# A change to a kernel

A Trainium2 kernel in raw Bass. Each change is traced through the code before it is run; then its result is given, and at the end why.

## The inputs

From the reference program:

~~~python
D_MODEL = 1024
BATCH = 1
SEQ = 1024
DEPTH = 1
CHUNK = 64
PLE_DIM = 256
RET_HEADS = 4
RET_QK_DIM = 64
RET_V_DIM = 128
RET_ROT_BASE = 10000.0
ATT_Q_HEADS = 8
ATT_KV_HEADS = 2
ATT_HEAD_DIM = 64
WINDOW = 128
WINDOW_CHUNKS = WINDOW // CHUNK
ROPE_THETA = 500000.0
ROPE_DIM = ATT_HEAD_DIM // 4
D_FF = 2816
CONV_WIDTH = 3
LN_EPS = 1e-5
RMS_EPS = 1e-6
NEG_INF = -1e30
ALPHA = (2.0 * DEPTH) ** 0.25
BETA = (8.0 * DEPTH) ** -0.25
RET_Q_W = RET_HEADS * RET_QK_DIM
RET_V_W = RET_HEADS * RET_V_DIM
ATT_Q_W = ATT_Q_HEADS * ATT_HEAD_DIM
ATT_KV_W = ATT_KV_HEADS * ATT_HEAD_DIM
IN_WIDTHS = (RET_Q_W, RET_Q_W, RET_V_W, RET_V_W, ATT_Q_W, ATT_KV_W, ATT_KV_W)
IN_SCALES = (1.0, 1.0, BETA, 1.0, 1.0, 1.0, BETA)
IN_SPLITS = tuple(int(s) for s in np.cumsum(IN_WIDTHS)[:-1])
IN_COLS = sum(IN_WIDTHS)
MIX_WIDTH = RET_V_W + ATT_Q_W
kernel_name = "hybrid_retention_swa_sink_layer"
_drawn_inputs = setup_inputs
def setup_inputs(seed: int = 0) -> dict:
    key = jax.random.key(seed)
    ks = jax.random.split(key, 16)
    def nrm(k, shape, scale):
        return jax.random.normal(k, shape, jnp.float32) * scale
    x = nrm(ks[0], (BATCH, SEQ, D_MODEL), 1.0)
    p = nrm(ks[1], (DEPTH, BATCH, SEQ, PLE_DIM), 1.0)
    positions = (jax.random.randint(ks[2], (BATCH, 1), 0, 4096, jnp.int32)
                 + jnp.arange(SEQ, dtype=jnp.int32)[None, :])
    col_scale = jnp.concatenate([jnp.full((w,), s, jnp.float32) for w, s in zip(IN_WIDTHS, IN_SCALES)])
    w_in = nrm(ks[3], (DEPTH, D_MODEL, IN_COLS), D_MODEL ** -0.5) * col_scale
    w_out = nrm(ks[4], (DEPTH, MIX_WIDTH, D_MODEL), MIX_WIDTH ** -0.5 * BETA)
    attn_sinks = nrm(ks[5], (DEPTH, ATT_Q_HEADS), 0.5)
    ln1_g = 1.0 + nrm(ks[6], (DEPTH, D_MODEL), 0.02)
    ln1_b = nrm(ks[7], (DEPTH, D_MODEL), 0.02)
    w_up = nrm(ks[8], (DEPTH, D_MODEL, 2 * D_FF), D_MODEL ** -0.5)
    conv_w = nrm(ks[9], (DEPTH, CONV_WIDTH, 2 * D_FF), CONV_WIDTH ** -0.5)
    conv_b = nrm(ks[10], (DEPTH, 2 * D_FF), 0.02)
    w_down = nrm(ks[11], (DEPTH, D_FF, D_MODEL), D_FF ** -0.5 * BETA)
    ln2_g = 1.0 + nrm(ks[12], (DEPTH, D_MODEL), 0.02)
    ln2_b = nrm(ks[13], (DEPTH, D_MODEL), 0.02)
    w_ple_gate = nrm(ks[14], (DEPTH, D_MODEL, D_MODEL), D_MODEL ** -0.5)
    w_ple_proj = nrm(ks[15], (DEPTH, PLE_DIM, D_MODEL), PLE_DIM ** -0.5)
    return {"x": x, "p": p, "positions": positions, "w_in": w_in, "w_out": w_out,
            "attn_sinks": attn_sinks, "ln1_g": ln1_g, "ln1_b": ln1_b, "w_up": w_up,
            "conv_w": conv_w, "conv_b": conv_b, "w_down": w_down, "ln2_g": ln2_g,
            "ln2_b": ln2_b, "w_ple_gate": w_ple_gate, "w_ple_proj": w_ple_proj}
def setup_inputs(seed=0):
    import zlib
    import numpy as np
    out = dict(_drawn_inputs(seed))
    spreads = {}
    factors = {'attn_sinks': 8.0,
     'ln1_g': 2.9,
     'ln1_b': 3.079,
     'conv_b': 7.234,
     'ln2_g': 3.214,
     'ln2_b': 3.055}
    for name, (base, spread) in spreads.items():
        noise = np.random.default_rng([zlib.crc32(name.encode()), seed]).standard_normal(out[name].shape)
        drawn = base * np.exp(spread * noise) if base else spread * noise
        out[name] = __import__('jax').numpy.asarray(drawn.astype(out[name].dtype))
    for name, factor in factors.items():
        out[name] = (out[name] * factor).astype(out[name].dtype)
    return out
~~~

## The kernel

This version passes the check below. Parts that the changes do not touch are left out, as marked.

~~~python
import numpy as np
import concourse.bass as bass
from concourse import mybir
from contextlib import ExitStack
P = 128
TOKENS = 1024
MODEL = 1024
NT = TOKENS // P
NK = MODEL // P
CHUNK = 64
RET_HEADS, RET_QK, RET_V = 4, 64, 128
Q_HEADS, KV_HEADS, HEAD = 8, 2, 64
PLE = 256
FF = 2816
NF = FF // P
PAIRS = NF // 2
# ... lines 17 to 21 left out
W = 512
# ... lines 23 to 26 left out
C_QDEC = C_IDENT + P
C_KDEC = C_QDEC + RET_HEADS
C_SDEC = C_KDEC + RET_HEADS
C_FREQ = C_SDEC + 2
C_MHALF = C_FREQ + NFREQ
# ... lines 32 to 37 stand in the diff
    ALU, ACT, AX = mybir.AluOpType, mybir.ActivationFunctionType, mybir.AxisListType
    ctx = ExitStack()
    with ctx:
        base = nc.sbuf_base + (-nc.sbuf_base) % 64
        def at(name, offset, shape, dt=fp32):
            return nc.alloc_sbuf_tensor_at(name, [P] + list(shape), dt, offset=base + offset)
        KB = 1024
        actT_hi = at("actT_hi", 0, [NK, TOKENS], f32r)
        actT_lo = at("actT_lo", 32 * KB, [NK, TOKENS], f32r)
        RES = 64 * KB
        xT_raw = at("xT_raw", RES, [NK, TOKENS])
        rqk = at("rqk", RES, [NT, 512])
        rvy = at("rvy", RES + 16 * KB, [NT, 512])
        res = at("res", RES, [2, NT, W])
        RNG = 96 * KB
        ring_hi = at("ring_hi", RNG, [RING, W], f32r)
        ring_lo = at("ring_lo", RNG + 24 * KB, [RING, W], f32r)
        down_hi = at("down_hi", RNG, [2, MODEL], f32r)
        down_lo = at("down_lo", RNG + 24 * KB, [2, MODEL], f32r)
        gT_hi = at("gT_hi", RNG + 8 * KB, [2, TOKENS], f32r)
        gT_lo = at("gT_lo", RNG + 32 * KB, [2, TOKENS], f32r)
        up1_hi = at("up1_hi", RNG + 16 * KB, [NK, 256], f32r)
        up1_lo = at("up1_lo", RNG + 40 * KB, [NK, 256], f32r)
        pT_hi = at("pT_hi", RNG, [2, TOKENS], f32r)
        pT_lo = at("pT_lo", RNG + 24 * KB, [2, TOKENS], f32r)
        ple_hi = at("ple_hi", RNG + 8 * KB, [2, MODEL], f32r)
        ple_lo = at("ple_lo", RNG + 32 * KB, [2, MODEL], f32r)
        gw1_hi = at("gw1_hi", RNG + 16 * KB, [4, W], f32r)
        gw1_lo = at("gw1_lo", RNG + 40 * KB, [4, W], f32r)
        RAW = 144 * KB
        w_raw = at("w_raw", RAW, [RAWS, W])
        conv_ab = at("conv_ab", RAW, [2, TOKENS])
        pT_raw = at("pT_raw", RAW, [2, TOKENS])
        sig = at("sig", RAW, [2, W])
        outs = at("outs", RAW + 4 * KB, [2, W])
# ... lines 73 to 79 left out
        MIX = M
# ... lines 81 to 103 left out
        aq = mix("aq", [2, 512])
# ... lines 105 to 109 left out
        gate_raw = at("gate_raw", MIX, [8, W])
        gw0_hi = at("gw0_hi", MIX + 16 * KB, [4, W], f32r)
        gw0_lo = at("gw0_lo", MIX + 24 * KB, [4, W], f32r)
        ple_raw = at("ple_raw", MIX + 32 * KB, [2, MODEL])
# ... lines 114 to 118 left out
        minus_half = cst[:, C_MHALF:C_END]
# ... lines 120 to 134 left out
        vare = small[:, 144:152]
        rstd = small[:, 152:160]
        nbias = small[:, 160:168]
        rsum = small[:, 168:176].rearrange("p (s h) -> p s h", s=2)
        psum = [ctx.enter_context(nc.psum_tensor(f"pair{j}", [P, 2 * W], fp32)) for j in range(4)]
        def bank(b):
            return psum[b // 2][:, (b % 2) * W:(b % 2 + 1) * W]
        def sem(name):
            return ctx.enter_context(nc.semaphore(name))
# ... lines 144 to 150 left out
        gate_in = [sem(f"gate_in{j}") for j in range(8)]
# ... lines 152 to 166 left out
        aqT, aqT_out, a_score, a_max, a_exp, a_prob, a_pT, a_pT_out, a_y = (
            sem(n) for n in ("aqT", "aqT_out", "a_score", "a_max", "a_exp", "a_prob", "a_pT", "a_pT_out", "a_y"))
        a_hi, a_lo, m_T, m_hi, m_lo = (sem(n) for n in ("a_hi", "a_lo", "m_T", "m_hi", "m_lo"))
        n_var, n_rstd, n_bias, n_z, n_gain, n_h, n_T, n_hi, n_lo, n_alpha = (
            sem(n) for n in ("n_var", "n_rstd", "n_bias", "n_z", "n_gain", "n_h", "n_T", "n_hi", "n_lo", "n_alpha"))
# ... lines 172 to 180 stand in the diff
        first_unit = {b: j * NT for j, b in enumerate(BLOCKS)}
        N_ACT_UNITS = 5 * NT
        OUT0, OUT1 = first_unit["out0"], first_unit["out1"]
        def tok(t, n=P):
            return slice(t * P, t * P + n)
        up_hi_t, up_lo_t = (up0_hi, up1_hi), (up0_lo, up1_lo)
        gw_hi_t, gw_lo_t = (gw0_hi, gw1_hi), (gw0_lo, gw1_lo)
        block = ctx.enter_context(nc.Block())
        @block.sync
        def _(sp):
            def weight(n):
                b, k = items[n]
                c = COLS[b]
                if n >= RAWS:
                    sp.wait_ge(w_lo, n - RAWS + 1)
# ... lines 196 to 200 left out
                sp.dma_start(w_raw[:, n % RAWS, 0:c], src).then_inc(w_in_s[n % RAWS], 16)
            def residual(u):
                if u >= 2:
                    sp.wait_ge(res_done, u - 1)
                else:
                    sp.wait_ge(r_gated, NT)
                sp.dma_start(stage[:, u % 2, :], x[tok(u % NT), (u // NT) * W:(u // NT + 1) * W])\
                    .then_inc(xres_in[u % 2], 16)
            for k in range(NK):
                sp.dma_start(xT_raw[:, k, :], xT[k * P:(k + 1) * P, :]).then_inc(xT_in[k], 16)
                weight(k)
                if k == 2:
                    sp.dma_start(cst[:, :], cst_in).then_inc(cst_in_s, 16)
                    sp.dma_start(posi.bitcast(mybir.dt.int32), pos).then_inc(pos_in_s, 16)
                    sp.dma_start(sink, sinks).then_inc(pos_in_s, 16)
                    sp.dma_start(convp[:, :, :], conv).then_inc(conv_in_s, 16)
# ... lines 217 to 226 left out
            sp.wait_ge(a_lo, NT)
            for j in range(2):
                sp.dma_start(gains[:, j, :, :], ln[j].partition_broadcast(P)).then_inc(gains_in, 16)
            residual(NT)
            residual(NT + 1)
            for f in range(2):
                sp.dma_start(up_raw[:, f, :], ff_up[f]).then_inc(up_in[f], 16)
            for u in range(NT + 2, 2 * NT):
                residual(u)
            sp.wait_ge(res_done, 2 * NT)
            for f in range(2):
                sp.dma_start(down_raw[:, f, :], ff_down[f]).then_inc(down_in[f], 16)
            sp.wait_ge(n_h, NT)
            for j in range(2):
                sp.dma_start(gains[:, j, :, :], ln[2 + j].partition_broadcast(P)).then_inc(gains_in, 16)
            with sp.Fori(1, PAIRS) as i:
                for f in range(2):
                    sp.wait_ge(up_lo_s, i * 2 + (f - 1))
                    sp.dma_start(up_raw[:, f, :], ff_up[bass.ds(i * 2 + f, 1), :, :].rearrange("o p n -> (o p) n")).then_inc(up_in[f], 16)
                for f in range(2):
                    sp.wait_ge(dn_lo_s, i * 2 + (f - 1))
                    sp.dma_start(down_raw[:, f, :], ff_down[bass.ds(i * 2 + f, 1), :, :].rearrange("o p n -> (o p) n")).then_inc(down_in[f], 16)
            sp.wait_ge(up_lo_s, 2 * PAIRS)
            for k in range(NK):
                sp.dma_start(gate_raw[:, k, :], w_gate[k * P:(k + 1) * P, 0:W]).then_inc(gate_in[k], 16)
# ... lines 252 to 258 stand in the diff
                sp.wait_ge(gw_lo, k + 1)
# ... lines 260 to 266 stand in the diff
        @block.tensor
        def _(pe):
            mm = nc.tensor.matmul
            def three(dst, a_h, a_l, b_h, b_l, first, last):
                mm(dst, a_h, b_h, start=first, stop=False)
                mm(dst, a_h, b_l, start=False, stop=False)
                return mm(dst, a_l, b_h, start=False, stop=last)
            def product(u, k, dst, n):
# ... lines 275 to 281 stand in the diff
                elif u - 2 < N_ACT_UNITS:
                    pe.wait_ge(taken, u - 1)
                else:
                    pe.wait_ge(res_done, u - 2 - OUT0 + 1)
                for k in range(NK):
# ... lines 287 to 292 stand in the diff
                last.then_inc(dense, 1)
            for k in range(NK):
                pe.wait_ge(x_lo, k + 1)
                pe.wait_ge(w_lo, k + 1)
                for t in range(NT):
                    last = product(t, k, bank(t), k)
# ... lines 299 to 302 left out
            for b in ("v", "akv"):
                for t in range(NT):
                    unit(first_unit[b] + t)
            def transpose(dst, src):
                return nc.tensor.transpose(dst, src, ident)
# ... lines 308 to 314 left out
            def ak_transpose(t):
# ... lines 316 to 318 left out
                transpose(bank(3)[:, 0:P], akv[:, t, 0:P]).then_inc(akT, 1)
# ... lines 320 to 347 left out
            def aq_transpose(t):
                pe.wait_ge(arotq_s, t + 1)
                if t:
                    pe.wait_ge(m_lo, t)
                for c in range(4):
                    last = transpose(bank(2)[:, tok(c)], aq[:, t % 2, tok(c)])
                last.then_inc(aqT, 1)
            def att_scores(t):
# ... lines 356 to 361 left out
                for e in range(2):
                    n = 2 * t + e
                    dst = bank(4 + e).rearrange("p (c g k) -> p c g k", c=2, g=KV_HEADS)
# ... lines 365 to 384 left out
            def att_output(t):
# ... lines 386 to 389 left out
                for e in range(2):
                    pt = probsT[:, e, :, :].rearrange("p (c g) q -> p c g q", c=2)
                    for g in range(KV_HEADS):
                        v = akv[:, t, P + g * HEAD:P + (g + 1) * HEAD] if e else \
                            v_even[:, t, g * HEAD:(g + 1) * HEAD]
                        last = mm(bank(3)[g * HEAD:(g + 1) * HEAD, e * 256:(e + 1) * 256], v, pt[:, :, g, :],
                                  start=True, stop=True)
                last.then_inc(a_y, 1)
            def mix_transpose(t):
                pe.wait_ge(r_gated, t + 1)
                pe.wait_ge(aqT_out, t + 1)
                for h in range(RET_HEADS):
                    last = transpose(bank(2)[:, tok(h)], rvy[:, t, tok(h)])
                last.then_inc(m_T, 1)
            for t in range(NT):
                ret_transpose(t)
                ak_transpose(t)
                unit(first_unit["gate"] + t)
                ret_scores(t)
# ... lines 409 to 420 stand in the diff
                    att_output(s - 3)
                if 1 <= s <= NT:
                    mix_transpose(s - 1)
                if 2 <= s <= NT + 1:
# ... lines 425 to 427 left out
            for t in range(3, NT):
                pe.wait_ge(m_lo, t + 1)
                pe.wait_ge(a_lo, t + 1)
                unit(OUT0 + t)
            def norm_transpose(n):
                t, pair = n % NT, psum[2 + n % 2]
                pe.wait_ge(n_h, n + 1)
                if n >= 2:
                    pe.wait_ge(n_lo, n - 1)
                elif n == 0:
                    pe.wait_ge(a_exp, 2 * NT)
                else:
                    pe.wait_ge(a_pT_out, 2 * NT)
                for k in range(NK):
                    last = transpose(pair[:, tok(k)], res[:, k // 4, t, tok(k % 4)])
                last.then_inc(n_T, 1)
# ... lines 444 to 447 left out
            def up_half(f, part, half):
                w_h, w_l = up_hi_t[f], up_lo_t[f]
                dst = psum[part][:, half * W:(half + 1) * W]
                cols, toks = slice(part * P, (part + 1) * P), slice(half * W, (half + 1) * W)
# ... lines 452 to 455 left out
            def up(f, i):
                pe.wait_ge(up_lo_s, i * 2 + (f + 1))
                for part in range(2):
                    pe.wait_ge(c_done, i * 4 + (2 * f + part - 1))
                    for half in range(2):
                        last = up_half(f, part, half)
                    last.then_inc(u_done, 1)
            pe.wait_ge(up_lo_s, 1)
            pe.wait_ge(n_lo, 4)
            pe.wait_ge(res_done, 2 * NT)
            up_half(0, 0, 0)
            norm_transpose(NT - 2)
            up_half(0, 1, 0)
            norm_transpose(NT - 1)
            pe.wait_ge(n_lo, NT)
            up_half(0, 0, 1).then_inc(u_done, 1)
            up_half(0, 1, 1).then_inc(u_done, 1)
            pe.wait_ge(up_lo_s, 2)
            for part in range(2):
                pe.wait_ge(c_done, part + 1)
# ... lines 476 to 494 stand in the diff
            with pe.Fori(2, PAIRS) as i:
# ... lines 496 to 530 stand in the diff
            def copy(dst, src):
                return A(dst, src, ACT.Copy)
            def used(n):
                b, k = divmod(n, NK)
# ... lines 535 to 538 left out
            def weight_hi(n):
# ... lines 540 to 543 left out
                copy(ring_hi[:, n % RING, 0:c], w_raw[:, n % RAWS, 0:c]).then_inc(w_hi, 1)
# ... lines 545 to 548 left out
            def take(u, dst, func=ACT.Copy):
                act.wait_ge(dense, u + 1)
                c = COLS[items[u][0]]
                A(dst, bank(u if u < NT else u % 2)[:, 0:c], func).then_inc(taken, 1)
            for k in range(NK):
                act.wait_ge(xT_in[k], 16)
                copy(actT_hi[:, k, :], xT_raw[:, k, :]).then_inc(x_hi, 1)
# ... lines 556 to 561 left out
            A(trig[:, 1, :, :], trig[:, 1, :, :], ACT.Sin).then_inc(sine_s, 1)
            A(trig[:, 0, :, :], trig[:, 0, :, :], ACT.Sin, scale=0.5).then_inc(sine_s, 1)
# ... lines 564 to 583 left out
            def ret_out(t):
# ... lines 585 to 588 left out
                A(square[:, :], bank(7), ACT.Square).then_inc(r_sq, 1)
# ... lines 590 to 597 left out
            def aq_transposed(t):
                act.wait_ge(aqT, t + 1)
                act.wait_ge(a_score, 2 * t) if t else act.wait_ge(r_ms, NT)
                copy(qT_att[:, :, :, :].rearrange("p e c i -> p c e i"),
                     bank(2).rearrange("p (c e i) -> p c e i", c=4, e=2)).then_inc(aqT_out, 1)
# ... lines 603 to 608 left out
            def mix_hi(t):
                act.wait_ge(m_T, t + 1)
                copy(actT_hi[:, 0:4, tok(t)], bank(2).rearrange("p (h q) -> p h q", h=4)).then_inc(m_hi, 1)
            def probs_transposed(t):
                for e in range(2):
# ... lines 614 to 616 left out
                    copy(probsT[:, e, :, :], bank(6 + e)).then_inc(a_pT_out, 1)
            def exps(t):
                for e in range(2):
# ... lines 620 to 626 left out
                    dst = bank(4 + e).rearrange("p (b k) -> p b k", b=4)
                    for b in range(4):
                        A(probs[:, e, b, 0:keys], dst[:, b, 0:keys], ACT.Exp, bias=sneg[:, e, b:b + 1],
                          scale=HEAD ** -0.5, accum_out=ssum[:, e, b:b + 1])
                    A(sinke[:, e, :], sinkd[:, e, :], ACT.Exp).then_inc(a_exp, 1)
            for s in range(NT + 3):
# ... lines 633 to 640 stand in the diff
                    next_weights(5, s - NT)
                if s == 0:
                    ret_out(NT - 1)
                if s >= 3:
# ... lines 645 to 653 left out
            def norm_z(n):
                t = n % NT
                act.wait_ge(n_bias, n + 1)
                r = res[:, :, t, :]
                A(r, r, ACT.Identity, bias=nbias[:, t:t + 1], scale=rstd[:, t:t + 1]).then_inc(n_z, 1)
            def norm_hi(n):
                act.wait_ge(n_T, n + 1)
                copy(actT_hi[:, :, tok(n % NT)], psum[2 + n % 2][:, :].rearrange("p (k q) -> p k q", k=NK))\
                    .then_inc(n_hi, 1)
            def residual_scaled(n):
                r = res[:, :, n % NT, :]
                A(r, r, ACT.Copy, scale=ALPHA).then_inc(n_alpha, 1)
            def up_split_hi(f, i):
                act.wait_ge(up_in[f], i * 16 + 16)
                act.wait_ge(u_done, i * 4 + (2 * f - 2)) if not isinstance(i, int) or i else None
                copy(up_hi_t[f][:, :, :], up_raw[:, f, :].rearrange("p (k n) -> p k n", k=NK)).then_inc(up_hi_s, 1)
            for t in range(NT + 1):
                if t:
                    norm_z(t - 1)
                if t >= 2 and t < NT:
                    norm_hi(t - 2)
# ... lines 675 to 680 left out
            for n in (NT - 2, NT - 1):
                norm_hi(n)
                residual_scaled(n)
            def conv_first(f, i):
                for part in range(2):
                    act.wait_ge(u_done, i * 4 + (2 * f + part + 1))
                    if not (isinstance(i, int) and i == 0 and f == 0):
                        act.wait_ge(g_lo, i * 2 + f)
# ... lines 689 to 705 stand in the diff
                if not last:
                    up_split_hi(0, i + 1)
# ... lines 708 to 747 stand in the diff
                act.wait_ge(gt_done, u + 1)
                if u >= 2:
                    act.wait_ge(gt_mul, u - 1)
                else:
                    act.wait_ge(pl_lo, 4)
                A(sig[:, u % 2, :], bank(u % 2), ACT.Sigmoid).then_inc(sig_s, 1)
        @block.vector
        def _(dve):
# ... lines 756 to 760 left out
            def settle():
                n = steps["n"]
                dve.wait_ge(dve_s, n if steps["loop"] is None else steps["loop"] + n)
            def subtract_lo(dst, src, hi):
                return V.tensor_tensor(dst, src, f32(hi), ALU.subtract)
# ... lines 766 to 774 left out
            for k in range(NK):
                dve.wait_ge(x_hi, k + 1)
                subtract_lo(actT_lo[:, k, :], xT_raw[:, k, :], actT_hi[:, k, :]).then_inc(x_lo, 1)
# ... lines 778 to 862 left out
            for t in range(NT):
# ... lines 864 to 886 left out
                if t < NT - 1:
                    dve.wait_ge(r_kv, t + 1)
                    for p in range(2):
                        dst, kv = state[:, (t + 1) % 2, p, :], bank(6)[:, p * 256:(p + 1) * 256]
# ... lines 891 to 929 left out
            for s in range(NT + 3):
# ... lines 931 to 945 left out
                if s >= 3:
                    t = s - 3
                    dve.wait_ge(a_hi, t + 1)
                    for e in range(2):
                        cols = slice(t * P + e * CHUNK, t * P + (e + 1) * CHUNK)
# ... lines 951 to 954 left out
                if 1 <= s <= NT:
                    t = s - 1
                    dve.wait_ge(m_hi, t + 1)
                    subtract_lo(actT_lo[:, 0:4, tok(t)], bank(2).rearrange("p (h q) -> p h q", h=4),
                                actT_hi[:, 0:4, tok(t)]).then_inc(m_lo, 1)
# ... lines 960 to 964 left out
            def norm_stats(n):
                t, s = n % NT, n % 2
                for h in range(2):
                    own(V.bn_stats(bnst[:, s, 6 * h:6 * h + 6], res[:, h, t, :]))
                settle()
                own(V.bn_aggr(mean[:, t, :], bnst[:, s, :]))
                settle()
                V.tensor_scalar(vare[:, t:t + 1], mean[:, t, 1:2], LN_EPS, None, ALU.add).then_inc(n_var, 1)
            def norm_bias(n):
                t = n % NT
                dve.wait_ge(n_rstd, n + 1)
                V.tensor_scalar(nbias[:, t:t + 1], mean[:, t, 0:1], rstd[:, t:t + 1], -1.0, ALU.mult, ALU.mult)\
                    .then_inc(n_bias, 1)
            def norm_gain(n):
                dve.wait_ge(n_z, n + 1)
                dve.wait_ge(gains_in, 32 if n < NT else 64)
                r = res[:, :, n % NT, :]
                V.tensor_tensor(r, r, gains[:, 0, :, :], ALU.mult).then_inc(n_gain, 1)
            def norm_lo(n):
                dve.wait_ge(n_hi, n + 1)
                subtract_lo(actT_lo[:, :, tok(n % NT)], psum[2 + n % 2][:, :].rearrange("p (k q) -> p k q", k=NK),
                            actT_hi[:, :, tok(n % NT)]).then_inc(n_lo, 1)
            def up_split_lo(f, i):
                dve.wait_ge(up_hi_s, i * 2 + (f + 1))
                subtract_lo(up_lo_t[f][:, :, :], up_raw[:, f, :].rearrange("p (k n) -> p k n", k=NK),
                            up_hi_t[f][:, :, :]).then_inc(up_lo_s, 1)
            for t in range(NT + 1):
                if t:
# ... lines 993 to 1002 stand in the diff
                    up_split_lo(0, 0)
                if t == 5:
                    up_split_lo(1, 0)
            for n in (NT - 2, NT - 1):
                norm_lo(n)
            def conv_taps(f, i):
                for part in range(2):
                    dve.wait_ge(c_init, i * 4 + (2 * f + part + 1))
                    par = convp[:, bass.ds(i * 2 + f, 1), part * 4:part * 4 + 4].rearrange("p o n -> p (o n)")
                    for back in (1, 2):
                        c, u = conv_ab[:, part, back:TOKENS], psum[part][:, 0:TOKENS - back]
                        ins = V.scalar_tensor_tensor(out=c, in0=u, scalar=par[:, 2 - back:3 - back], in1=c,
                                                     op0=ALU.mult, op1=ALU.add)
                        if back == 1:
# ... lines 1017 to 1050 stand in the diff
            with dve.Fori(1, PAIRS - 1) as i:
                steps["loop"], steps["n"] = i * own_per_turn, before - own_per_turn
                turn(i, False, False)
# ... lines 1054 to 1103 stand in the diff
            G.memset(qT_ret[:, :, :, :, :], 0.0).then_inc(zero_s, 1)
            G.memset(kT_att[:, :, :], 0.0).then_inc(zero_s, 1)
            G.memset(v_even[:, 0, :], 0.0).then_inc(zero_s, 1)
            pool.wait_ge(zero_s, 3)
            for t in range(NT):
                pool.wait_ge(taken, 2 * NT + t + 1)
                own_rows, next_rows = slice(0, CHUNK), slice(CHUNK, P)
                G.tensor_copy(v_even[own_rows, t, :], akv[own_rows, t, P:2 * P]).then_inc(veven_s, 1)
                pool.wait_ge(veven_s, 2 * t + 1)
                if t < NT - 1:
                    G.tensor_copy(v_even[next_rows, t + 1, :], akv[next_rows, t, P:2 * P]).then_inc(veven_s, 1)
                    pool.wait_ge(veven_s, 2 * t + 2)
            for t in range(NT):
# ... lines 1117 to 1119 left out
                G.tensor_tensor(rms[:, t % 2, :], rsum[:, t % 2, :], minus_half, ALU.pow).then_inc(r_rms, 1)
                if t == 1:
                    pool.wait_ge(rot_s, NT)
                    G.memset(probs[:, 0, :, CHUNK:P], 0.0).then_inc(zero_s, 1)
            def norm_add(n):
# ... lines 1125 to 1139 stand in the diff
    same, later = i // CHUNK == j // CHUNK, i // CHUNK > j // CHUNK
    c = np.zeros((P, C_END), np.float64)
    scale = RET_QK ** -0.5
    for h, g in enumerate(gamma):
        d = np.where(same, g ** np.abs(i - j), np.where(later, g ** np.maximum(i - j, 0), 0.0))
# ... lines 1145 to 1156 left out
def kernel(x, p, positions, w_in, w_out, attn_sinks, ln1_g, ln1_b, w_up, conv_w, conv_b,
# ... lines 1158 to 1166 left out
    aq, akv = 1536 + heads, np.arange(2048, 2304)
# ... lines 1168 to 1191 left out
~~~

## The check

Each version is built for the chip and then run in the instruction-level simulator with its race detector on. The run must end, and the outputs must be finite and agree with the reference within bounds. A version can fail by a data race, a semaphore race, a deadlock, NaN or inf, wrong values, a read of memory that it has not written, or a refusal by the build. The simulator fills memory that was never written with NaN and refuses most reads of bytes that still belong to an earlier tile. The race detector takes semaphore waits and drains, with what follows from them, as order. Queue order serves between TensorE's matmuls and transposes, except in the row-tile case below; on another engine it does not order a compute instruction's write after an earlier compute instruction's read, whatever the distance. It also counts as data races, when nothing orders them, two engines on one PSUM bank and 32-partition quadrant, reads included; two matmuls from different row tiles of one tiling mode into one bank and quadrant; and two Pool instructions in which different Q7 cores both read or both write the same 16 partitions, the cores being counted from each operand's start partition. A wait on an engine's compute instruction covers its earlier compute instructions. Most reads of SBUF or PSUM bytes last written under another tensor's name are refused, padding included.

## Change 1, to the kernel above

~~~diff
--- before.py
+++ after.py
@@ -32,6 +32,9 @@
 C_END = C_MHALF + RET_HEADS
 BLOCKS = ("qk", "v", "akv", "gate", "aq", "out0", "out1")
 COLS = {"qk": 512, "v": 512, "akv": 256, "gate": 512, "aq": 512, "out0": 512, "out1": 512}
+HALVES = (slice(0, TOKENS // 2), slice(TOKENS // 2, TOKENS))
+LAST_PAIRS = (3, 2, 0, 1, 3, 0, 1, 3)
+NORM_AHEAD = 2
 RING, RAWS = 12, 4
 def build(nc, xT, x, pT, pos, w_in, w_out, sinks, ln, ff_up, ff_down, conv, w_gate, w_ple, cst_in, out):
     fp32, f32r = mybir.dt.float32, mybir.dt.float32r
@@ -172,9 +175,9 @@
         up_hi_s, up_lo_s, dn_hi_s, dn_lo_s = (sem(n) for n in ("up_hi", "up_lo", "dn_hi", "dn_lo"))
         u_done, c_init, c_done, gelu_s, g_mul, g_hi, g_lo, d_done, d_added = (
             sem(n) for n in ("u_done", "c_init", "c_done", "gelu", "g_mul", "g_hi", "g_lo", "d_done", "d_added"))
-        gw_hi, gw_lo, gw_used, pl_hi, pl_lo, pl_done, gt_done, sig_s, gt_mul, gt_add = (
+        gw_hi, gw_lo, gw_used, pl_hi, pl_lo, pl_done, gt_done, sig_s, gt_mul, gt_add0, gt_add1 = (
             sem(n) for n in ("gw_hi", "gw_lo", "gw_used", "pl_hi", "pl_lo", "pl_done", "gt_done", "sig",
-                             "gt_mul", "gt_add"))
+                             "gt_mul", "gt_add0", "gt_add1"))
         def f32(ap):
             return ap.bitcast(fp32)
         items = [(b, k) for b in BLOCKS for k in range(NK)]
@@ -252,7 +255,7 @@
             sp.wait_ge(dn_lo_s, 2 * PAIRS)
             for k in range(2):
                 sp.dma_start(ple_raw[:, k, :], w_ple[k * P:(k + 1) * P, :]).then_inc(ple_in, 16)
-            sp.wait_ge(g_lo, 2 * PAIRS)
+            sp.wait_ge(g_lo, 2 * PAIRS + 1)
             for k in range(2):
                 sp.dma_start(pT_raw[:, k, :], pT[k * P:(k + 1) * P, :]).then_inc(ple_in, 16)
             for k in range(NK):
@@ -260,7 +263,7 @@
                 sp.dma_start(gate_raw[:, k, :], w_gate[k * P:(k + 1) * P, W:2 * W]).then_inc(gate_in[k], 16)
             for u in range(2 * NT):
                 h, t = divmod(u, NT)
-                sp.wait_ge(gt_add, u + 1)
+                sp.wait_ge((gt_add0, gt_add1)[h], t + 1)
                 sp.dma_start(out[tok(t), h * W:(h + 1) * W], outs[:, u % 2, :]).then_inc(out_s[u % 2], 16)
             for j in range(2):
                 sp.wait_ge(out_s[j], 16 * NT)
@@ -275,7 +278,7 @@
                 t, c = u % NT, COLS[items[n][0]]
                 return three(dst[:, 0:c], actT_hi[:, k, tok(t)], actT_lo[:, k, tok(t)],
                              ring_hi[:, n % RING, 0:c], ring_lo[:, n % RING, 0:c], k == 0, k == NK - 1)
-            def unit(u):
+            def unit(u, midway=None):
                 b, t = u // NT, u % NT
                 if u < NT + 2:
                     pe.wait_ge(taken, u - NT + 1)
@@ -287,6 +290,8 @@
                     n = b * NK + k
                     if t == 0:
                         pe.wait_ge(w_lo, n + 1)
+                    if midway is not None and k == NK // 2:
+                        midway()
                     last = product(u, k, bank(u % 2), n)
                     if t == NT - 1 and k < NK - 1:
                         last.then_inc(w_used, 1)
@@ -409,12 +414,10 @@
                 if t:
                     ret_output(t - 1)
             for s in range(NT + 3):
-                if 1 <= s <= NT:
-                    aq_transpose(s - 1)
                 if s >= NT:
                     pe.wait_ge(m_lo, s - NT + 1)
                     pe.wait_ge(a_lo, s - NT + 1)
-                unit(first_unit["aq"] + s)
+                unit(first_unit["aq"] + s, (lambda: aq_transpose(s - 1)) if 1 <= s <= NT else None)
                 if s == 0:
                     ret_output(NT - 1)
                 if s >= 3:
@@ -476,19 +479,21 @@
                 for half in range(2):
                     last = up_half(1, part, half)
                 last.then_inc(u_done, 1)
+            def down_unit(t, pair, tiles=(0, 1)):
+                for half in range(2):
+                    cols = slice(half * W, (half + 1) * W)
+                    for f in tiles:
+                        last = three(pair[:, cols], gT_hi[:, f, tok(t)], gT_lo[:, f, tok(t)],
+                                     down_hi[:, f, cols], down_lo[:, f, cols], f == 0, f == 1)
+                if f == 1:
+                    last.then_inc(d_done, 1)
             def down_units(i, first):
                 pe.wait_ge(g_lo, i * 2 + 2)
                 pe.wait_ge(dn_lo_s, i * 2 + 2)
                 for t in range(NT):
                     if t > 1 or not first:
                         pe.wait_ge(d_added, i * NT + (t - 1))
-                    for half in range(2):
-                        dst = psum[2 + t % 2][:, half * W:(half + 1) * W]
-                        for f in range(2):
-                            last = three(dst, gT_hi[:, f, tok(t)], gT_lo[:, f, tok(t)],
-                                         down_hi[:, f, half * W:(half + 1) * W],
-                                         down_lo[:, f, half * W:(half + 1) * W], f == 0, f == 1)
-                    last.then_inc(d_done, 1)
+                    down_unit(t, psum[2 + t % 2])
             up(0, 1)
             down_units(0, True)
             up(1, 1)
@@ -496,35 +501,56 @@
                 up(0, i)
                 down_units(i - 1, False)
                 up(1, i)
-            down_units(PAIRS - 1, False)
-            pe.wait_ge(pl_lo, 4)
-            pe.wait_ge(c_done, 4 * PAIRS)
-            for u in range(2 * NT):
+            before = (PAIRS - 1) * NT
+            pe.wait_ge(g_lo, 2 * PAIRS - 1)
+            pe.wait_ge(dn_lo_s, 2 * PAIRS)
+            pe.wait_ge(d_added, before)
+            for t in range(4):
+                if t >= 2:
+                    pe.wait_ge(c_done, 4 * PAIRS - 3 + t)
+                down_unit(t, psum[LAST_PAIRS[t]], (0,))
+            for t in range(NT):
+                if t % 4 == 0:
+                    pe.wait_ge(g_lo, 2 * PAIRS + t // 4)
+                if t < 4:
+                    down_unit(t, psum[LAST_PAIRS[t]], (1,))
+                else:
+                    pe.wait_ge(d_added, before + 1 + max(j for j in range(t) if LAST_PAIRS[j] == LAST_PAIRS[t]))
+                    down_unit(t, psum[LAST_PAIRS[t]])
+                if t == NT - 2:
+                    norm_transpose(NT)
+            def gate_unit(u):
                 h, t = divmod(u, NT)
                 if u >= 2:
-                    pe.wait_ge(gt_mul, u - 1)
-                for k in range(2):
-                    last = three(bank(2 + u % 2), pT_hi[:, k, tok(t)], pT_lo[:, k, tok(t)],
-                                 ple_hi[:, k, h * W:(h + 1) * W], ple_lo[:, k, h * W:(h + 1) * W],
-                                 k == 0, k == 1)
-                last.then_inc(pl_done, 1)
+                    pe.wait_ge(sig_s, u - 1)
+                else:
+                    pe.wait_ge(d_added, PAIRS * NT)
                 if h == 0:
+                    pe.wait_ge(n_lo, NT + t + 1)
+                for k in range(NK):
                     if t == 0:
-                        pe.wait_ge(d_added, NT * PAIRS)
-                    norm_transpose(NT + t)
-                    pe.wait_ge(n_lo, NT + t + 1)
-                if u >= 2:
-                    pe.wait_ge(sig_s, u - 1)
-                for k in range(NK):
-                    n = h * NK + k
-                    if t == 0:
-                        pe.wait_ge(gw_lo, n + 1)
+                        pe.wait_ge(gw_lo, h * NK + k + 1)
+                    if k == NK // 2 and h == 0 and t + 1 < NT:
+                        norm_transpose(NT + t + 1)
                     last = three(bank(u % 2), actT_hi[:, k, tok(t)], actT_lo[:, k, tok(t)],
                                  gw_hi_t[k // 4][:, k % 4, :], gw_lo_t[k // 4][:, k % 4, :],
                                  k == 0, k == NK - 1)
                     if t == NT - 1 and k < NK - 1:
                         last.then_inc(gw_used, 1)
                 last.then_inc(gt_done, 1)
+            def ple_unit(u):
+                h, t = divmod(u, NT)
+                pe.wait_ge(gt_mul, u - 1) if u >= 2 else pe.wait_ge(pl_lo, 4)
+                for k in range(2):
+                    last = three(bank(2 + u % 2), pT_hi[:, k, tok(t)], pT_lo[:, k, tok(t)],
+                                 ple_hi[:, k, h * W:(h + 1) * W], ple_lo[:, k, h * W:(h + 1) * W],
+                                 k == 0, k == 1)
+                last.then_inc(pl_done, 1)
+            for u in range(2 * NT):
+                gate_unit(u)
+                if u:
+                    ple_unit(u - 1)
+            ple_unit(2 * NT - 1)
         @block.scalar
         def _(act):
             A = nc.scalar.activation
@@ -633,8 +659,6 @@
                 if 1 <= s <= NT:
                     aq_transposed(s - 1)
                 if s < NT:
-                    if s >= 2:
-                        act.wait_ge(aqT, s - 1)
                     take(4 * NT + s, aq[:, s % 2, :])
                     next_weights(4, s)
                 else:
@@ -689,17 +713,29 @@
                     par = convp[:, bass.ds(i * 2 + f, 1), part * 4:part * 4 + 4].rearrange("p o n -> p (o n)")
                     A(conv_ab[:, part, :], psum[part][:, :], ACT.Identity, scale=par[:, 2:3], bias=par[:, 3:4])\
                         .then_inc(c_init, 1)
-            def gelu(f, i):
+            def gelu(f, i, parts=(slice(0, TOKENS),)):
                 act.wait_ge(c_done, i * 4 + (2 * f + 1))
-                A(conv_ab[:, 0, :], conv_ab[:, 0, :], ACT.Gelu_apprx_tanh).then_inc(gelu_s, 1)
-            def gated_hi(f, i):
-                act.wait_ge(g_mul, i * 2 + (f + 1))
+                for toks in parts:
+                    A(conv_ab[:, 0, toks], conv_ab[:, 0, toks], ACT.Gelu_apprx_tanh).then_inc(gelu_s, 1)
+            def gated_hi(f, i, parts=(slice(0, TOKENS),)):
                 if not (isinstance(i, int) and i == 0):
                     act.wait_ge(d_done, i * NT)
-                copy(gT_hi[:, f, :], conv_ab[:, 0, :]).then_inc(g_hi, 1)
+                for j, toks in enumerate(parts):
+                    act.wait_ge(g_mul, i * 2 + (f + 1 + j))
+                    copy(gT_hi[:, f, toks], conv_ab[:, 0, toks]).then_inc(g_hi, 1)
             def down_split_hi(f, i):
                 act.wait_ge(down_in[f], i * 16 + 16)
                 copy(down_hi[:, f, :], down_raw[:, f, :]).then_inc(dn_hi_s, 1)
+            def gate_hi(n):
+                k = n % NK
+                act.wait_ge(gate_in[k], 16 * (n // NK + 1))
+                if n >= NK:
+                    act.wait_ge(gw_used, k + 1) if k < NK - 1 else act.wait_ge(gt_done, NT)
+                elif k == 0:
+                    act.wait_ge(u_done, 4 * PAIRS - 2)
+                elif k == 4:
+                    act.wait_ge(u_done, 4 * PAIRS)
+                copy(gw_hi_t[k // 4][:, k % 4, :], gate_raw[:, k, :]).then_inc(gw_hi, 1)
             def turn(i, last):
                 conv_first(0, i)
                 gelu(0, i)
@@ -708,40 +744,40 @@
                 gated_hi(0, i)
                 for f in range(2):
                     down_split_hi(f, i)
+                if last:
+                    for k in range(4):
+                        gate_hi(k)
                 conv_first(1, i)
-                gelu(1, i)
+                parts = HALVES if last else (slice(0, TOKENS),)
+                gelu(1, i, parts)
                 if not last:
                     up_split_hi(1, i + 1)
-                gated_hi(1, i)
+                gated_hi(1, i, parts)
+                if last:
+                    for k in range(4, NK):
+                        gate_hi(k)
             act.wait_ge(conv_in_s, 16)
             act.wait_ge(dense, len(BLOCKS) * NT)
             turn(0, False)
             with act.Fori(1, PAIRS - 1) as i:
                 turn(i, False)
             turn(PAIRS - 1, True)
-            def gate_hi(n):
-                k = n % NK
-                act.wait_ge(gate_in[k], 16 * (n // NK + 1))
-                if n >= NK:
-                    act.wait_ge(gw_used, k + 1) if k < NK - 1 else act.wait_ge(gt_done, NT)
-                elif k == 0 or k == 4:
-                    act.wait_ge(u_done, 4 * PAIRS)
-                copy(gw_hi_t[k // 4][:, k % 4, :], gate_raw[:, k, :]).then_inc(gw_hi, 1)
-            for k in range(NK):
-                gate_hi(k)
+            for t in range(3):
+                norm_z(NT + t)
+                if t == 1:
+                    norm_hi(NT)
             act.wait_ge(ple_in, 64)
             act.wait_ge(d_done, NT * PAIRS)
             for k in range(2):
                 copy(pT_hi[:, k, :], pT_raw[:, k, :]).then_inc(pl_hi, 1)
                 copy(ple_hi[:, k, :], ple_raw[:, k, :]).then_inc(pl_hi, 1)
-            norm_z(NT)
-            norm_z(NT + 1)
             for u in range(2 * NT):
                 h, t = divmod(u, NT)
                 if h == 0:
-                    norm_hi(NT + t)
-                    if t + 2 < NT:
-                        norm_z(NT + t + 2)
+                    if t + 1 < NT:
+                        norm_hi(NT + t + 1)
+                    if t + 3 < NT:
+                        norm_z(NT + t + 3)
                     if t == NT - 1:
                         for k in range(NK):
                             gate_hi(NK + k)
@@ -993,10 +1029,11 @@
                     norm_bias(t - 1)
                 if t < NT:
                     residual_add(NT + t)
+                if t:
+                    norm_gain(t - 1)
+                if t < NT:
                     dve.wait_ge(res_done, NT + t + 1)
                     norm_stats(t)
-                if t:
-                    norm_gain(t - 1)
                 if 2 <= t < NT:
                     norm_lo(t - 2)
                 if t == 3:
@@ -1017,34 +1054,48 @@
                             own(ins)
                             settle()
                     ins.then_inc(c_done, 1)
-            def gated(f, i):
-                dve.wait_ge(gelu_s, i * 2 + (f + 1))
+            def gated(f, i, parts=(slice(0, TOKENS),)):
                 dve.wait_ge(c_done, i * 4 + (2 * f + 2))
-                V.tensor_tensor(conv_ab[:, 0, :], conv_ab[:, 0, :], conv_ab[:, 1, :], ALU.mult).then_inc(g_mul, 1)
-                dve.wait_ge(g_hi, i * 2 + (f + 1))
-                subtract_lo(gT_lo[:, f, :], conv_ab[:, 0, :], gT_hi[:, f, :]).then_inc(g_lo, 1)
+                for j, toks in enumerate(parts):
+                    dve.wait_ge(gelu_s, i * 2 + (f + 1 + j))
+                    a, b = conv_ab[:, 0, toks], conv_ab[:, 1, toks]
+                    V.tensor_tensor(a, a, b, ALU.mult).then_inc(g_mul, 1)
+                for j, toks in enumerate(parts):
+                    dve.wait_ge(g_hi, i * 2 + (f + 1 + j))
+                    subtract_lo(gT_lo[:, f, toks], conv_ab[:, 0, toks], gT_hi[:, f, toks]).then_inc(g_lo, 1)
             def down_split_lo(f, i):
                 dve.wait_ge(dn_hi_s, i * 2 + (f + 1))
                 subtract_lo(down_lo[:, f, :], down_raw[:, f, :], down_hi[:, f, :]).then_inc(dn_lo_s, 1)
-            def down_add(i, t):
+            def down_add(i, t, pair):
                 dve.wait_ge(d_done, i * NT + (t + 1))
                 r = res[:, :, t, :]
-                V.tensor_tensor(r, r, psum[2 + t % 2][:, :].rearrange("p (h n) -> p h n", h=2), ALU.add)\
+                V.tensor_tensor(r, r, psum[pair][:, :].rearrange("p (h n) -> p h n", h=2), ALU.add)\
                     .then_inc(d_added, 1)
+            def gate_lo(n):
+                k = n % NK
+                dve.wait_ge(gw_hi, n + 1)
+                subtract_lo(gw_lo_t[k // 4][:, k % 4, :], gate_raw[:, k, :], gw_hi_t[k // 4][:, k % 4, :])\
+                    .then_inc(gw_lo, 1)
             def turn(i, first, last):
                 conv_taps(0, i)
                 if not first:
                     for t in range(NT):
-                        down_add(i - 1, t)
+                        down_add(i - 1, t, 2 + t % 2)
                 if not last:
                     up_split_lo(0, i + 1)
                 gated(0, i)
                 for f in range(2):
                     down_split_lo(f, i)
+                if last:
+                    for k in range(4):
+                        gate_lo(k)
                 conv_taps(1, i)
                 if not last:
                     up_split_lo(1, i + 1)
-                gated(1, i)
+                gated(1, i, HALVES if last else (slice(0, TOKENS),))
+                if last:
+                    for k in range(4, NK):
+                        gate_lo(k)
             dve.wait_ge(n_alpha, NT)
             turn(0, True, False)
             own_per_turn, before = 4, steps["n"]
@@ -1054,50 +1105,64 @@
             assert steps["n"] == before
             steps["loop"], steps["n"] = None, before + own_per_turn * (PAIRS - 2)
             turn(PAIRS - 1, False, True)
-            def gate_lo(n):
-                k = n % NK
-                dve.wait_ge(gw_hi, n + 1)
-                subtract_lo(gw_lo_t[k // 4][:, k % 4, :], gate_raw[:, k, :], gw_hi_t[k // 4][:, k % 4, :])\
-                    .then_inc(gw_lo, 1)
-            for k in range(NK):
-                gate_lo(k)
-            for t in range(NT):
-                down_add(PAIRS - 1, t)
-                if t < 2:
-                    dve.wait_ge(d_added, (PAIRS - 1) * NT + t + 1)
-                    norm_stats(NT + t)
-            for k in range(2):
-                dve.wait_ge(pl_hi, 2 * k + 1)
-                subtract_lo(pT_lo[:, k, :], pT_raw[:, k, :], pT_hi[:, k, :]).then_inc(pl_lo, 1)
-                dve.wait_ge(pl_hi, 2 * k + 2)
-                subtract_lo(ple_lo[:, k, :], ple_raw[:, k, :], ple_hi[:, k, :]).then_inc(pl_lo, 1)
+            def stats(t):
+                dve.wait_ge(d_added, (PAIRS - 1) * NT + t + 1)
+                norm_stats(NT + t)
+            def add(*tiles):
+                for t in tiles:
+                    down_add(PAIRS - 1, t, LAST_PAIRS[t])
+            add(0)
+            stats(0)
+            add(1)
+            stats(1)
+            add(2)
             norm_bias(NT)
+            add(3)
+            norm_gain(NT)
             norm_bias(NT + 1)
-            dve.wait_ge(d_added, PAIRS * NT)
-            norm_stats(NT + 2)
-            norm_gain(NT)
+            stats(2)
+            add(4)
             norm_gain(NT + 1)
-            for u in range(2 * NT):
+            add(5)
+            norm_bias(NT + 2)
+            add(6)
+            norm_lo(NT)
+            norm_gain(NT + 2)
+            add(7)
+            stats(3)
+            def gate_mul(u):
                 h, t = divmod(u, NT)
-                if h == 0:
-                    if t + 2 < NT:
-                        norm_bias(NT + t + 2)
-                    norm_lo(NT + t)
-                    if t + 3 < NT:
-                        norm_stats(NT + t + 3)
-                    if t + 2 < NT:
-                        norm_gain(NT + t + 2)
-                    if t == NT - 1:
-                        for k in range(NK):
-                            gate_lo(NK + k)
                 dve.wait_ge(pl_done, u + 1)
                 dve.wait_ge(sig_s, u + 1)
                 if u >= 2:
                     dve.wait_ge(out_s[u % 2], 16 * (u // 2))
                 o = outs[:, u % 2, :]
                 V.tensor_tensor(o, bank(2 + u % 2), sig[:, u % 2, :], ALU.mult).then_inc(gt_mul, 1)
-                dve.wait_ge(gt_mul, u + 1)
-                V.tensor_tensor(o, o, res[:, h, t, :], ALU.add).then_inc(gt_add, 1)
+                if h:
+                    dve.wait_ge(gt_mul, u + 1)
+                    V.tensor_tensor(o, o, res[:, h, t, :], ALU.add).then_inc(gt_add1, 1)
+            for t in range(NT):
+                if t + 1 < NT:
+                    norm_lo(NT + t + 1)
+                if t + 3 < NT:
+                    norm_bias(NT + t + 3)
+                if t == 0:
+                    for k in range(2):
+                        dve.wait_ge(pl_hi, 2 * k + 1)
+                        subtract_lo(pT_lo[:, k, :], pT_raw[:, k, :], pT_hi[:, k, :]).then_inc(pl_lo, 1)
+                        dve.wait_ge(pl_hi, 2 * k + 2)
+                        subtract_lo(ple_lo[:, k, :], ple_raw[:, k, :], ple_hi[:, k, :]).then_inc(pl_lo, 1)
+                if t + 4 < NT:
+                    stats(t + 4)
+                if t + 3 < NT:
+                    norm_gain(NT + t + 3)
+                if t == NT - 1:
+                    for k in range(NK):
+                        gate_lo(NK + k)
+                if t:
+                    gate_mul(t - 1)
+            for u in range(NT - 1, 2 * NT):
+                gate_mul(u)
         @block.gpsimd
         def _(pool):
             G = nc.gpsimd
@@ -1125,15 +1190,30 @@
                 pool.wait_ge(n_gain, n + 1)
                 r = res[:, :, n % NT, :]
                 G.tensor_tensor(r, r, gains[:, 1, :, :], ALU.add).then_inc(n_h, 1)
-            for first in (0, NT):
-                for n in range(first, first + NT):
-                    t = n % NT
-                    pool.wait_ge(n_var, n + 1)
-                    G.tensor_tensor(rstd[:, t:t + 1], vare[:, t:t + 1], minus_half[:, 0:1], ALU.pow)\
-                        .then_inc(n_rstd, 1)
-                    if t:
-                        norm_add(n - 1)
-                norm_add(first + NT - 1)
+            def gate_add(u):
+                pool.wait_ge(gt_mul, u + 1)
+                o = outs[:, u % 2, :]
+                G.tensor_tensor(o, o, res[:, 0, u, :], ALU.add).then_inc(gt_add0, 1)
+            def norm_rstd(n):
+                t = n % NT
+                pool.wait_ge(n_var, n + 1)
+                G.tensor_tensor(rstd[:, t:t + 1], vare[:, t:t + 1], minus_half[:, 0:1], ALU.pow)\
+                    .then_inc(n_rstd, 1)
+            norm_rstd(0)
+            for n in range(1, NT):
+                norm_add(n - 1)
+                norm_rstd(n)
+            norm_add(NT - 1)
+            for t in range(NORM_AHEAD):
+                norm_rstd(NT + t)
+            for t in range(NT):
+                norm_add(NT + t)
+                if t + NORM_AHEAD < NT:
+                    norm_rstd(NT + t + NORM_AHEAD)
+                if t >= NT // 2:
+                    gate_add(t - NT // 2)
+            for u in range(NT // 2, NT):
+                gate_add(u)
 def retention_constants():
     gamma = 1.0 - 2.0 ** (-5.0 - np.arange(RET_HEADS))
     i, j = np.arange(P)[None, :], np.arange(P)[:, None]
~~~

### Trace

1. The hunks, in order.
- Constants `HALVES`, `LAST_PAIRS`, `NORM_AHEAD` are added.
- `gt_add` splits into `gt_add0` and `gt_add1`.
- SP waits `g_lo` 23 before `pT_raw`, and the split semaphores before output DMAs.
- `unit` gains `midway`; `aq_transpose` (bank 2) moves inside it.
- PE: `down_unit`, a reordered last pair over psum 0..3, `norm_transpose(NT)` inside it, and `gate_unit`/`ple_unit`.
- ACT: the `aqT` wait goes; halves in `gelu` and `gated_hi`; `gate_hi` moves into the last turn with `u_done` 42; norm work shifts.
- DVE: `norm_gain` before `norm_stats`; halves in `gated`; `gate_lo` moved; a new tail.
- Pool: `norm_add`/`norm_rstd` reordered; `gate_add` on `outs` and `res`.

2. Does removing `act.wait_ge(aqT, s - 1)` expose `aq[:, s % 2]`? Its old reader is `aq_transpose(s-2)`, which brings `aqT` to s-1. ACT runs `aq_transposed(s-1)` first, and that waits `aqT` >= s. For s=2 it waits 2, more than the removed 1. Closed.

3. Can `midway` deadlock or clash? At s=1, `aq_transpose(0)` needs `arotq_s` 1, from the take of the unit before. At s=8 it sits in the out0 unit after k=0..3, so those weights must not depend on `aqT` 8. ACT splits block-5 weights by `next_weights(4, s)` for s<8, before `aq_transposed(7)`; the body is left out. A ring of 12 leaves four slots beyond an eight-slice block, which fits k=0..3. Bank 2 is guarded by `m_lo` >= t, and the open group sits in bank 0 or 1. Nothing printed blocks it.

4. First norm. DVE at t runs bias(t-1), residual_add, gain(t-1), stats(t). Pool runs rstd(0), add(0), rstd(1), and so on. At t=1, bias(0) needs `n_rstd` 1, gain(0) needs `n_z` 1, and stats(1) gives `n_var` 2. Pool add(0) needs `n_gain` 1, then rstd(1). At t=2 bias(1) needs `n_rstd` 2, already reachable. At t=8 gain(7) feeds add(7). No cycle.

5. Half counts in the last turn, i=10, f=1. `gelu_s` reaches 22 and 23; DVE waits 22+j. `g_mul` gives 22, 23; ACT waits 22+j. `g_hi` is waited at 22+j and `g_lo` ends at 23. SP's 2*11+1 is 23, so `conv_ab` is free before `pT_raw` lands. The subtract reads DVE's own product, ordered through `g_mul`, ACT and `g_hi`.

6. Early gate weights. `gate_hi(0)` waits `u_done` 42, which is up(0,10) complete; the old wait was 44. Is gw0 free? Offsets of `up0_*` are left out. up(1,10) reads the `up1` buffers, which the printed offsets put under gw1, and k=4 still waits 44. `gate_raw` is loaded after `up_lo_s` 22, which DVE reaches in turn 9, so `gate_hi(0)` does not wait on its own turn. DVE's `gate_lo(0..3)` before `conv_taps(1, 10)` has all its hi copies ahead of `conv_first(1)` on ACT.

7. Last down pair. PE waits `d_added` 80, then tile 0 of t=0..3 goes to psum 3, 2, 0, 1. For t=2 it waits `c_done` 43 (part 0 of up 1), for t=3 it waits 44. Those taps follow ACT's `c_init`, so both readers are finished. Tile 0 starts each bank; tile 1 has start False and nothing else writes these pairs between. By the Trainium skill's PSUM page a start clears bits only in its own bank, so open groups in other banks stay intact. `d_done` rises only when f ends at 1: 81..88.

8. Reuse of pairs: t=4 waits 81 for psum 3, t=5 waits 83 for psum 0, t=6 waits 84 for psum 1, t=7 waits 85 for psum 3. `norm_transpose(8)` uses psum 2, last held by t=1 and freed at 82, implied by 84. Its `n_h` 9 needs gain(8), after add(3), which needs only `d_done` 84. DVE then runs bias(9), stats(2), add(4), gain(9), add(5), bias(10), add(6), norm_lo(8), gain(10), add(7), stats(3). ACT gives z(8), z(9), hi(8), z(10). add(4) does not await the transpose, so t=7 is released.

9. Gate tail. gate(0) waits `d_added` 88, freeing psum 0, psum 1 and psum 3. At k=4 it transposes tile 9 into psum 3 with `n_lo` 8 and `n_h` 10. ACT reaches norm_hi(9) after the ple copies, which need `d_done` 88 and `ple_in` 64. DVE t=0 runs lo(9), bias(11), the ple subtracts, stats(4), gain(11); ACT gives hi(9) then z(11). At t=1: lo(10), bias(12), stats(5), gain(12), gate_mul(0); `pl_done` 1 follows gate(1), whose `n_lo` 10 is already made. At t=7: ACT gate_hi(15) needs `gt_done` 8; gate(7) needs `n_lo` 16 from DVE t=6 and `sig_s` 6. No cycle.

10. Pool against the output ring. gate_mul(2), DVE t=3, needs `out_s[0]` 16, hence gate_add(0), at Pool t=4. Before it Pool needs `n_gain` 13 (DVE t=1) and `n_var` 15 (DVE t=2). gate_mul(3) at DVE t=4 needs gate_add(1), Pool t=5, after `n_gain` 14 and `n_var` 16, both made by DVE t=3. gate_mul(5) needs gate_add(3) at Pool t=7, after `n_gain` 16, made at DVE t=4. gate_mul(6) needs gate_add(4), after the loop. Each is available.

11. `gate_add` reads `res` written earlier by Pool. Is that ordered? `gt_mul` follows `sig_s`, then `gt_done`, then the n_lo and n_h waits on PE, so the Pool write is covered. All operands are SBUF, legal for Pool. Each `gt_add` semaphore has one producer. `outs` overlays `pT_raw`: DVE's first write waits `sig_s`, and ACT's first sigmoid waits `pl_lo` 4, covering DVE's earlier reads.

12. Banks 0..3 in the tail are guarded by `sig_s` u-1 and `gt_mul` u-1. `gw_used` 1..7 and `gt_done` 8 precede the second gate weights. `mean` and `vare` rewrites follow the old reads through `n_z` and `n_rstd`.

13. The riskiest new access is tile 0 of t=2 into psum 0, closed by `c_done` 43. The hidden `up0` offsets and `next_weights` are the remaining doubt. The forecast is a pass.

Verdict before the run: it passes the check (chance of passing: 86 in 100).

### Result

The version passed the check.

## Why change 1 passed

A near version failed with a semaphore race:

~~~text
SemaphoreRace: DVE (I-6310) increments semaphore 210:gt_add from 8 to 9 and is not ordered after SP (I-352)'s wait for it >= 8, which can be met by Pool (I-6500) (incremented it to 8) and also by this update: on hardware the wait may pass after either.
~~~

From that version to this one (the hunks that bear on the fault; 9 others are left out):

~~~diff
--- before.py
+++ after.py
@@ -174,7 +176,7 @@
         u_done, c_init, c_done, gelu_s, g_mul, g_hi, g_lo, d_done, d_added = (
             sem(n) for n in ("u_done", "c_init", "c_done", "gelu", "g_mul", "g_hi", "g_lo", "d_done", "d_added"))
-        gw_hi, gw_lo, gw_used, pl_hi, pl_lo, pl_done, gt_done, sig_s, gt_mul, gt_add = (
+        gw_hi, gw_lo, gw_used, pl_hi, pl_lo, pl_done, gt_done, sig_s, gt_mul, gt_add0, gt_add1 = (
             sem(n) for n in ("gw_hi", "gw_lo", "gw_used", "pl_hi", "pl_lo", "pl_done", "gt_done", "sig",
-                             "gt_mul", "gt_add"))
+                             "gt_mul", "gt_add0", "gt_add1"))
         def f32(ap):
             return ap.bitcast(fp32)
@@ -262,5 +264,5 @@
             for u in range(2 * NT):
                 h, t = divmod(u, NT)
-                sp.wait_ge(gt_add, u + 1)
+                sp.wait_ge((gt_add0, gt_add1)[h], t + 1)
                 sp.dma_start(out[tok(t), h * W:(h + 1) * W], outs[:, u % 2, :]).then_inc(out_s[u % 2], 16)
             for j in range(2):
@@ -1126,5 +1141,5 @@
                 if h:
                     dve.wait_ge(gt_mul, u + 1)
-                    V.tensor_tensor(o, o, res[:, h, t, :], ALU.add).then_inc(gt_add, 1)
+                    V.tensor_tensor(o, o, res[:, h, t, :], ALU.add).then_inc(gt_add1, 1)
             for t in range(NT):
                 if t + 1 < NT:
@@ -1179,5 +1194,5 @@
                 pool.wait_ge(gt_mul, u + 1)
                 o = outs[:, u % 2, :]
-                G.tensor_tensor(o, o, res[:, 0, u, :], ALU.add).then_inc(gt_add, 1)
+                G.tensor_tensor(o, o, res[:, 0, u, :], ALU.add).then_inc(gt_add0, 1)
             def norm_rstd(n):
                 t = n % NT
~~~

The easiest place to break is the hand-over of `outs` to SP. Pool adds the residual for outputs 0 to 7 in `gate_add`. DVE adds it for 8 to 15 under `if h:`.

In the near version both incremented one `gt_add`, and SP waited `sp.wait_ge(gt_add, u + 1)`. The message names SP's wait for 8, Pool's increment to 8 and DVE's increment from 8 to 9. Besides `pl_done` and `sig_s`, which do not depend on output 7 being sent, `gate_mul(8)` waits `dve.wait_ge(out_s[u % 2], 16 * (u // 2))`, which is `out_s[0]` at 64. That covers outputs 0, 2, 4 and 6, not 7. So DVE's first increment is ordered neither after SP's wait for output 7 nor after Pool's `gate_add(7)`. With Pool at 7, DVE's increment could make 8, and SP could send `outs[:, 1, :]` before or during the residual add (not run).

Here Pool alone raises `gt_add0`, DVE alone raises `gt_add1`, and SP waits `(gt_add0, gt_add1)[h]` for `t + 1`. Output 7 needs `gt_add0` at 8, which only `gate_add(7)` can give.

The deciding rule is behind the message: an increment that could also meet a wait must be ordered after that wait or after the increments that the wait counted. The danger of the early send follows from the code. The simulator pass settles nothing about the chip.

The trace in hindsight. The forecast was right. Step 11 decided it: "Each `gt_add` semaphore has one producer". It did not work through why one shared count would fail at 8.

Step 3 counts one slice too few in "after k=0..3, so those weights must not depend on `aqT` 8" and "which fits k=0..3". In `unit`, `pe.wait_ge(w_lo, n + 1)` stands before `midway()`, so at k=4 of the first out0 unit PE also waits for n=44, `w_lo` 45. Five slices must be ready before `aq_transpose(7)`.

Step 3 also guessed at the body of `next_weights`, and step 6 left the `up0` offsets open. The pass settles both for the check: the run ended and no refusal or race arose.

To carry over. When work that raises one semaphore is split between two engines, check at the hand-over whether the second engine's first increment is ordered after every wait on the first engine's last count, or after the increment that makes that count; if neither, look for a separate semaphore per producer.
